# A change to a kernel

A Trainium2 kernel in raw Bass. Each change is traced through the code before it is run; then its result is given, and at the end why.

## The inputs

From the reference program:

~~~python
D_MODEL = 2048
BATCH = 1
SEQ = 512
DEPTH = 2
GRID_W = 64
HEAD_DIM = 128
A_HEADS = 8
A_KV_HEADS = 2
B_HEADS = 4
B_Q_LORA = 512
B_KV_LORA = 256
B_NOPE = 128
B_ROPE = 64
B_V = 128
C_HEADS = 4
WIN_ROWS = 8
WIN_COLS = 16
D_MIX = A_HEADS * HEAD_DIM + B_HEADS * B_V + C_HEADS * HEAD_DIM
Q_BLOCK = 128
ROPE_THETA = 10000.0
NORM_EPS = 1e-6
IN_SPLITS = (
    A_HEADS * HEAD_DIM,
    A_KV_HEADS * HEAD_DIM,
    A_KV_HEADS * HEAD_DIM,
    A_HEADS * HEAD_DIM,
    B_Q_LORA,
    B_KV_LORA,
    B_ROPE,
    B_HEADS * B_V,
    C_HEADS * HEAD_DIM,
    C_HEADS * HEAD_DIM,
    C_HEADS * HEAD_DIM,
    C_HEADS * HEAD_DIM,
)
D_IN = sum(IN_SPLITS)
D_MIX_2 = D_MODEL
EPS = 1e-6
SWA_HEAD_DIM = 64
SWA_HEADS = D_MIX_2 // 2 // SWA_HEAD_DIM
SWA_KV_HEADS = 4
SWA_GROUP = SWA_HEADS // SWA_KV_HEADS
SWA_WIDTH = SWA_HEADS * SWA_HEAD_DIM
SWA_KV_WIDTH = SWA_KV_HEADS * SWA_HEAD_DIM
WINDOW = 128
ROT_DIM = SWA_HEAD_DIM // 4
ROPE_THETA_2 = 500000.0
SG_GROUPS = 8
def setup_inputs(seed=0):
    out = dict(first_inputs(seed))
    for name, value in second_inputs(seed + 1).items():
        if name != "x":
            out[name + "_2"] = value
    return out
def setup_inputs(seed=0):
    import zlib
    import numpy as np
    out = dict(_drawn_inputs(seed))
    spreads = {}
    factors = {'b_mod_2': 4.894,
     'g_post_2': 4.7,
     'swa_sinks_2': 37.338,
     'sg_b_2': 4.845,
     'sg_ln_g_2': 8.0,
     'sg_ln_b_2': 47.18,
     'gla_b_gate_2': 6.691,
     'gla_norm_g_2': 5.774}
    for name, (base, spread) in spreads.items():
        noise = np.random.default_rng([zlib.crc32(name.encode()), seed]).standard_normal(out[name].shape)
        drawn = base * np.exp(spread * noise) if base else spread * noise
        out[name] = __import__('jax').numpy.asarray(drawn.astype(out[name].dtype))
    for name, factor in factors.items():
        out[name] = (out[name] * factor).astype(out[name].dtype)
    return out
~~~

## The kernel

This version passes the check below. Parts that the changes do not touch are left out, as marked.

~~~python
from contextlib import ExitStack
import numpy as np
import concourse.bass as bass
from concourse import mybir
F32 = mybir.dt.float32
F32R = mybir.dt.float32r
I32 = mybir.dt.int32
ALU = mybir.AluOpType
ACT = mybir.ActivationFunctionType
AX = mybir.AxisListType
P = 128
SEQ = 512
TT = SEQ // P
DM = 2048
KC = DM // P
PW = 512
ND = KC // 2
RS, RH = 2, 4
NOUT = DM // PW
NIN, NIN2 = 12, 11
NINS = NIN, NIN2
NP, NP2 = NIN + NOUT, NIN2 + NOUT
EPS = 1e-6
HD = 128
A_H, A_KV, B_H, C_H = 8, 2, 4, 4
B_Q, B_KV, B_NOPE, B_ROPE, B_V = 512, 256, 128, 64, 128
GRID_W = 64
DIN1 = 5952
# ... lines 29 to 35 stand in the diff
RPB_R, RPB_C = 15, 31
RPB_P = 2 * GRID_W - 1
GM = 14
MASKED = -1e30
S_H, S_KV, S_D, ROT = 16, 4, 64, 16
S_SC = S_D ** -0.5
SG_G, SG_C = 8, 64
G_H, G_DK, G_DV, G_RANK, CHUNK = 4, 64, 128, 16, 64
PAIRS = S_H // 2 * TT
LEVELS = 6
# ... lines 46 to 49 left out
    def __init__(self, sem, per, credit=0):
        self.sem, self.per, self.credit = sem, per, credit
        self.made = 0
    def at(self, blk, l, n):
        return l * self.per[blk] + (self.credit + n + (2 * self.per[0] if blk else 0))
    def next(self):
        self.made += 1
        return self.sem
    def now(self, blk, l):
        return self.at(blk, l, self.made)
def tables():
    t = np.arange(SEQ)
    row, col = t // GRID_W, t % GRID_W
# ... lines 63 to 79 left out
def tables_2():
# ... lines 81 to 87 left out
    same = u // CHUNK == t // CHUNK
    sums = np.zeros((P, LEVELS + 2, P), np.float32)
    masks = np.zeros((P, LEVELS + 2, P), np.float32)
    for n in range(LEVELS):
        half = CHUNK >> (n + 1)
# ... lines 93 to 101 left out
def build(nc, io, only_first=False):
    with ExitStack() as ctx:
# ... lines 104 to 121 left out
        Y = sb("Y", [P, TT, DM])
# ... lines 123 to 139 left out
        ss = sb("ss", [P, 64])
# ... lines 141 to 163 left out
        PP, ZQ, ZT, ZK, ZV = 0, 4096, 8192, 10240, 12288
        def view(first, *shape, of=zone):
            size = int(np.prod(shape))
            names = "abcd"[:len(shape)]
            v = of[:, first:first + size]
            if len(shape) == 1:
                return v
            return v.rearrange(f"p ({' '.join(names)}) -> p {' '.join(names)}",
                               **{n: s for n, s in zip(names, shape)})
# ... lines 173 to 177 left out
        bank = [ctx.enter_context(nc.psum_tensor(f"bank{i}", [P, 512], F32)) for i in range(8)]
        LIN, JOB, OUTB, SCORE, TURN = bank[0:4], bank[0:2], bank[2:4], bank[4:6], bank[6:8]
        PAST = [bank[0:2], bank[6:8]]
        LEVEL = [bank[4:6], bank[0:2]]
        XP = bank[4:8]
        PAIR_SCORE, PAIR_TURN, PAIR_OUT, PAIR_JOB = [bank[2:4], bank[4:6]], bank[6], [bank[7], bank[1]], bank[0]
        MSUM = bank[7]
        SIDE = bank[4:6]
        rpb_dram = nc.dram_tensor("rpb_pad", (2 * C_H * RPB_R, RPB_P), F32, kind="Internal").ap()
# ... lines 187 to 190 left out
        def sem(name):
            return ctx.enter_context(nc.semaphore(name))
        def count(name, per1, per2=None, credit=0):
            return Count(sem(name), (per1, per1 if per2 is None else per2), credit)
# ... lines 195 to 223 left out
        prep = count("prep", 15, 18, credit=TT)
# ... lines 225 to 230 left out
        S_READY, LA_READY, SG_READY, QC_READY, Y_READY = 8, 9, 10, 11, 13
# ... lines 232 to 246 left out
        ajob_ev = count("ajob_ev", 0, 17, credit=2)
        ge_done = count("ge_done", 0, 2 + 2 * LEVELS)
        gt_done = count("gt_done", 0, 28)
        gte_done = count("gte_done", 0, 28)
        gs_done = count("gs_done", 0, 28)
# ... lines 252 to 258 stand in the diff
        mod_landed = [count(f"mod_landed{s}", 16 * NIN * KC // 2, 0) for s in range(2)]
        mod_used = count("mod_used", NIN * KC, 0, credit=2)
        mod_sum = count("mod_sum", NIN, 0, credit=1)
        mod_ev = count("mod_ev", NIN, 0, credit=1)
        mod_row = count("mod_row", 16 * NIN, 0, credit=1)
        dve_link = count("dve_link", DVE_LINKS1, DVE_LINKS2)
# ... lines 265 to 271 left out
        g_c = view(ZQ, C_H, GM, GRID_W)
        q_a, kv_a = view(ZQ, TT, A_H * HD), view(ZV, TT, 2 * A_KV * HD)
        qT_a, kT_a = view(ZT, 4, SEQ), view(ZK, A_KV, SEQ)
        cq_b, ckv_b = view(ZQ, TT, B_Q), view(ZV, TT, B_CKV_W)
# ... lines 276 to 288 left out
        def tok(t):
            return slice(t * P, (t + 1) * P)
        def scores_c(h, t):
            return [(qT_c[:, h, tok(t)], kT_c[:, h, :])]
# ... lines 293 to 331 left out
        q_s, kv_s = view(ZQ, TT, S_H * S_D), view(ZV, TT, 2 * S_KV * S_D)
# ... lines 333 to 338 left out
        SINK = 2 * P
        J_KT, J_QT = 1, 3
        def pair_heads(hp):
            return 8 * (hp // 4) + hp % 4, 8 * (hp // 4) + 4 + hp % 4
# ... lines 343 to 346 left out
        u_g, v_g = view(ZQ, TT, PW), view(ZQ + 2048, TT, PW)
# ... lines 348 to 350 left out
        qk_g, vv_g = view(ZV, TT, 2, G_H * G_DK), view(ZK, TT, G_H * G_DV)
        gate_w, gate_b, gla_g = view(PP + 3136, 256), view(PP + 3392, 256), view(PP + 3648, G_DV)
# ... lines 353 to 357 left out
            "p (r t w n) -> p r t w n", r=2, t=2, w=2)
        qkT = view(6656, 2, 4, P, of=late)
        sacc = view(7680, TT, 2, 2 * P, of=late)
        kt_g, qc_g = view(10752, TT, 256, of=late), view(11776, TT, 256, of=late)
# ... lines 362 to 368 stand in the diff
                            qcT[:, 2 * pr:2 * pr + 2, :, :].rearrange("p t h n -> p (t h n)")) for pr in range(2)]
        @block.sync
        def _(sp):
            def double(blk, l, p, j, w, col, width=PW):
                sp.wait_ge(lo_done.sem, lo_done.at(blk, l, p * ND + j + 1 - RS))
                apart(sp)
                src = w[bass.ds(l, 1), 2 * j * P:(2 * j + 2) * P, bass.ds(col, width)]
                sp.dma_start(stage[:, j % RS, :, 0:width], src.rearrange("o (a p) n -> p (o a) n", p=P))\
# ... lines 377 to 380 left out
            def out_panel(blk, l, p, w, first=0, last=ND):
                for j in range(first, last):
                    double(blk, l, p, j, w, (p - NINS[blk]) * PW)
            def spread(dst, src, landed):
                sp.dma_start(dst, src.broadcast_to([P, src.shape[-1]])).then_inc(landed.sem, 16)
            sp.dma_start(rows[0:KC, :], io["c_2"].rearrange("o (k p) -> (o k) p", p=P)).then_inc(boot_dma, 16)
            for t in range(TT):
                sp.dma_start(Y[:, t, :], x_in[:, t, :]).then_inc(boot_x[t], 16)
            sp.wait_ge(boot_pe, 1)
            with sp.Fori(0, 2) as l:
# ... lines 391 to 412 left out
                for n, name in enumerate(("a_q_norm", "a_k_norm")):
                    src = io[name][bass.ds(l, 1), :]
                    sp.dma_start(view(PP + 2560 + n * HD, HD), src.broadcast_to([P, HD])).then_inc(a_in.sem, 16)
# ... lines 416 to 448 left out
            def rows_in(first, src):
                n = src.shape[-1] // P
                sp.dma_start(rows[first:first + n, :], src.rearrange("o (k p) -> (o k) p", p=P)).then_inc(small_in.sem, 16)
            with sp.Fori(0, 2) as l:
# ... lines 453 to 479 left out
                for half in range(2):
                    sp.dma_start(gate_w[half * G_RANK:(half + 1) * G_RANK, :],
# ... lines 482 to 487 left out
                sp.wait_ge(gelu_dve.sem, gelu_dve.at(1, l, 4))
                apart(sp)
                sp.dma_start(gmasks, io["gla_masks"]).then_inc(gla_in.sem, 16)
                sp.dma_start(gsum, io["gla_sums"]).then_inc(gla_in.sem, 16)
                for j in range(ND):
                    double(1, l, 10, j, io["w_in_2"], 3 * PW + SU0)
                out_panel(1, l, NIN2, io["w_out_2"], 0, LEAD)
                sp.wait_ge(prep.sem, prep.at(1, l, Y_READY + 1))
                apart(sp)
                spread(view(ZT, DM), mod_dram[one, 2 * DM:3 * DM], gain_in)
                spread(view(ZV, DM), io["b_mod_2"][one, 2 * DM:3 * DM], gain_in)
                spread(view(ZK, DM), io["g_post_2"][one, :], gain_in)
                out_panel(1, l, NIN2, io["w_out_2"], LEAD)
                sp.wait_ge(x_saved.sem, x_saved.at(1, l, 16 * TT))
                apart(sp)
                sp.dma_start(xs, x_dram).then_inc(end_in.sem, 16)
                with sp.Fori(NIN2 + 1, NP2) as p:
                    out_panel(1, l, p, io["w_out_2"])
# ... lines 506 to 508 left out
        def _(pe):
            def panel(blk, l, p, width=PW, src=None, n0=0, row=None, between=None):
                if src is not None:
                    for k in range(4):
                        turns(blk, l, n0, k, src)
                for j in range(ND):
                    pe.wait_ge(lo_done.sem, lo_done.at(blk, l, p * ND + j + 1))
                    for a in range(2):
                        k = 2 * j + a
                        hi_w, lo_w = whi[:, j % RH, a, 0:width], wlo[:, j % RH, a, 0:width]
                        if src is not None:
                            pe.wait_ge(xp_free.sem, xp_free.at(blk, l, n0 + k + 1))
                            if k + 4 < KC:
                                turns(blk, l, n0, k + 4, src)
                        for t in range(TT):
                            if k == 0:
                                pe.wait_ge(lin_free[t].sem, lin_free[t].at(blk, l, p))
                            out = LIN[t][:, 0:width]
                            hi_x, lo_x = act_hi[:, k, tok(t)], act_lo[:, k, tok(t)]
                            pe.matmul(out, hi_x, lo_w, start=(k == 0), stop=False)
                            pe.matmul(out, hi_x, hi_w, start=False, stop=False)
                            mm = pe.matmul(out, lo_x, hi_w, start=False, stop=(k == KC - 1))
                            if k == KC - 1:
                                mm.then_inc(lin_done.sem, 1)
                    if j < ND - 1:
                        mm.then_inc(w_used.sem, 1)
                    if j == 0 and row is not None:
                        mod_row_sum(l, row)
# ... lines 537 to 542 stand in the diff
                for t in range(TT):
                    tr = pe.transpose(XP[k % 4][:, tok(t)], src[:, t, tok(k)], ident[:, :])
                tr.then_inc(xp_done.sem, 1)
            def job(blk, l, n, jb):
# ... lines 547 to 549 left out
                if kind == "turn":
                    for t, src in enumerate(parts):
                        mm = pe.transpose(JOB[n % 2][0:width, t * src.shape[0]:(t + 1) * src.shape[0]], src,
                                          ident[0:src.shape[0], 0:src.shape[0]])
                else:
                    for r, (lhs, rhs) in enumerate(parts):
                        mm = pe.matmul(JOB[n % 2][0:lhs.shape[-1], 0:width], lhs, rhs, start=(r == 0), stop=(r == len(parts) - 1))
                mm.then_inc(job_done.sem, 1)
            def score(blk, l, br, i):
# ... lines 559 to 561 left out
                for r, (lhs, rhs) in enumerate(parts):
                    mm = pe.matmul(SCORE[u % 2][:, 0:P * len(range(TT))], lhs, rhs, start=(r == 0),
                                   stop=(r == len(parts) - 1))
                mm.then_inc(score_done.sem, 1)
            def turn(blk, l, br, i):
# ... lines 567 to 569 left out
                for kt in range(len(range(TT))):
                    mm = pe.transpose(TURN[u % 2][:, tok(kt)], probs[:, u % 4, tok(kt)], ident[:, :])
                mm.then_inc(turn_done.sem, 1)
            def pv(blk, l, br, i):
# ... lines 574 to 577 left out
                for n, kt in enumerate(tiles):
                    mm = pe.matmul(OUTB[u % 2][:, 0:HD], probsT[:, u % 4, tok(n)], br["v"](i // 4, kt),
                                   start=(n == 0), stop=(n == len(tiles) - 1))
                mm.then_inc(pv_done.sem, 1)
# ... lines 582 to 609 left out
            with pe.Fori(0, 2) as l:
# ... lines 611 to 630 left out
                pe.wait_ge(prep.sem, prep.at(0, l, A_READY + 1))
# ... lines 632 to 666 left out
            def pair_job(l, n):
# ... lines 668 to 670 left out
                for t in range(TT):
                    mm = pe.transpose(PAIR_JOB[:, tok(t)], x[:, t, tok(c)], ident[:, :])
                mm.then_inc(job_done.sem, 1)
            def pair_score(l, i):
                hp, n = i // 4, i % 4
# ... lines 676 to 678 left out
                for e in range(2):
                    half = slice(e * S_D, (e + 1) * S_D)
                    mm = pe.matmul(PAIR_SCORE[i % 2][e][:, SINK - w:SINK], qT_p[half, hp % 4, tok(n)],
                                   kT_p[half, hp // 4, ks[0] * P:(ks[-1] + 1) * P], start=True, stop=True)
                mm.then_inc(score_done.sem, 1)
            def pair_turn(l, i):
# ... lines 685 to 687 left out
                for e in range(2):
                    for x in range(nk):
                        c = SINK - (nk - x) * P
                        mm = pe.transpose(PAIR_TURN[:, tok(e * nk + x)], probs_p[:, i % 3, e, c:c + P], ident[:, :])
                mm.then_inc(turn_done.sem, 1)
            def pair_pv(l, i):
# ... lines 694 to 696 left out
                for e, h in enumerate(pair_heads(i // 4)):
                    v = (S_KV + h // 4) * S_D
                    c = e * S_D
                    for x, kt in enumerate(ks):
                        mm = pe.matmul(PAIR_OUT[i % 2][:, c:c + S_D], probsT_p[:, i % 4, tok(e * len(ks) + x)], kv_s[:, kt, v:v + S_D],
                                       start=(x == 0), stop=(x == len(ks) - 1))
                mm.then_inc(pv_done.sem, 1)
            def swa(l):
                for n in range(J_KT, J_QT + 1):
                    pair_job(l, n)
                for i in range(PAIRS + 3):
                    if i % 4 == 0 and i < PAIRS:
                        hp = i // 4
# ... lines 710 to 719 left out
            def ajob(l, n, parts):
                pe.wait_ge(ajob_ev.sem, ajob_ev.at(1, l, n + 1 - 2))
                for lhs, rhs, c, w in parts:
                    mm = pe.matmul(OUTB[n % 2][:, c:c + w], lhs, rhs, start=True, stop=True)
# ... lines 724 to 726 left out
            def level_turns(l, g, level, t):
# ... lines 728 to 732 left out
                for w in range(2):
                    for hp in range(2):
                        src = qk_g[:, t, w, tok(hp)] if level == LEVELS else qke[:, s % 2, t % 2, w, tok(hp)]
                        mm = pe.transpose(TURN[g % 2][:, tok(2 * w + hp)], src, ident[:, :])
                mm.then_inc(gt_done.sem, 1)
            def level_scores(l, g):
# ... lines 739 to 743 left out
                for hp in range(2):
                    for e in range(2):
                        half = slice(e * G_DK, (e + 1) * G_DK)
                        mm = pe.matmul(LEVEL[g % 2][e][:, tok(hp)], qkT[half, g % 2, 2 + hp, :], qkT[half, g % 2, hp, :],
                                       start=True, stop=True)
                mm.then_inc(gs_done.sem, 1)
            def rank_sums(l, j):
# ... lines 751 to 753 left out
                for k in (2 * j, 2 * j + 1):
# ... lines 755 to 758 left out
                    mm = pe.matmul(out[0:G_RANK, :], cgw_hl[:, k, 0, :], act_lo[:, k, :], start=False, stop=False)
                    if k == KC - 1:
                        both().then_inc(job_done.sem, 1)
            def gate_sums(l):
                pe.wait_ge(job_ev.sem, job_ev.at(1, l, J_CG + 1))
                pe.wait_ge(sg_in.sem, sg_in.at(1, l, 112))
                for pr in range(2):
                    apart(pe)
                    for i in range(2):
                        mm = pe.matmul(SIDE[(J_GATE + pr) % 2][:, i * 256:(i + 1) * 256], cgT[0:2 * G_RANK, tok(2 * pr + i)],
                                       gate_w[0:2 * G_RANK, :], start=True, stop=True)
                    mm.then_inc(job_done.sem, 1)
            def spatial(l, j):
                if j == 3:
                    pe.wait_ge(job_ev.sem, job_ev.at(1, l, J_SGT))
                    for n in range(2):
                        apart(pe)
                        for i in range(4):
                            mm = pe.transpose(SIDE[(J_SGT + n) % 2][:, tok(i)], sg_wt[:, 4 * n + i, :], ident[:, :])
                        mm.then_inc(job_done.sem, 1)
                if j in (5, 6):
                    if j == 5:
                        pe.wait_ge(prep.sem, prep.at(1, l, SG_READY + 1))
                    for n in (2 * j - 10, 2 * j - 9):
                        pe.wait_ge(job_ev.sem, job_ev.at(1, l, max(J_SG, J_SG + n + 1 - 2)))
                        apart(pe)
                        for i in range(2):
                            g = 2 * n + i
                            mm = pe.matmul(SIDE[(J_SG + n) % 2][:, i * 256:(i + 1) * 256], sg_wT[:, g, :],
                                           v_g[:, :, g * SG_C:(g + 1) * SG_C], start=True, stop=True)
                        mm.then_inc(job_done.sem, 1)
            def gla(l):
                pe.wait_ge(job_ev.sem, job_ev.at(1, l, 20))
                pe.wait_ge(gla_in.sem, gla_in.at(1, l, 32))
                pe.wait_ge(prep.sem, prep.at(1, l, LA_READY + 1))
                for n_, (level, pr) in enumerate(((CUM, 0), (CUM, 1), (TAIL, 0), (TAIL, 1))):
                    decay_sums(l, n_, level, pr)
                ajob(l, 4, [(la[:, t, tok(hp)], gsum[:, CUM, CHUNK - 1:P:CHUNK], hp * 8 + 2 * t, 2)
                            for hp in range(2) for t in range(TT)])
                for pr in range(2):
                    pe.wait_ge(prep.sem, prep.at(1, l, QC_READY + pr + 1))
                    job(1, l, 20 + pr, JOBS_QC[pr])
                pe.wait_ge(ge_done.sem, ge_done.at(1, l, 2))
                for c in range(7):
                    t, half = c // 2, slice(c % 2 * CHUNK, (c % 2 + 1) * CHUNK)
                    pe.wait_ge(job_ev.sem, job_ev.at(1, l, 22 + c + 1 - 2))
                    apart(pe)
                    for hp in range(2):
                        for e in range(2):
                            h = 2 * hp + e
                            mm = pe.matmul(JOB[c % 2][e * G_DK:(e + 1) * G_DK, tok(hp)],
                                           kt_g[half, t, h * G_DK:(h + 1) * G_DK], vv_g[half, t, tok(h)],
                                           start=True, stop=True)
                    mm.then_inc(job_done.sem, 1)
# ... lines 813 to 815 left out
                for g in range(len(order) + 1):
# ... lines 817 to 820 left out
                            k = pr * LEVELS + level + 2
                            if level < LEVELS and k < 2 * LEVELS:
                                decay_sums(l, 5 + k, k % LEVELS, k // LEVELS)
                    if g >= 1:
# ... lines 825 to 844 stand in the diff
                job(1, l, 0, turn_job([rows[0:88, :]], P, None))
                pe.wait_ge(job_ev.sem, job_ev.at(1, l, 1))
                panel(1, l, 0, src=xs)
                apart(pe)
# ... lines 849 to 851 left out
                pe.wait_ge(prep.sem, prep.at(1, l, S_READY + 1))
                swa(l)
                apart(pe)
                panel(1, l, 7, between=lambda j: rank_sums(l, j))
                panel(1, l, 8, between=lambda j: gate_sums(l) if j == 4 else None)
                panel(1, l, 9)
# ... lines 858 to 864 stand in the diff
                    panel(1, l, p)
        @block.scalar
        def _(act):
            def split_hi(blk, l, p, j, width=PW):
# ... lines 869 to 871 left out
                act.activation(whi[:, j % RH, :, 0:width], stage[:, j % RS, :, 0:width], ACT.Copy)\
                   .then_inc(hi_done.sem, 1)
            def panel(blk, l, p, take, width=PW, after=True, next_width=PW, between=None, turned=None, row=None):
                if turned:
                    for k in range(2 * LEAD):
                        turned(k)
                for j in range(LEAD, ND):
                    split_hi(blk, l, p, j, width)
                    if turned:
                        turned(2 * j)
                        turned(2 * j + 1)
                    if between:
                        between(j)
                if after:
                    for j in range(LEAD):
                        split_hi(blk, l, p + 1, j, next_width)
                if row is not None:
# ... lines 889 to 891 left out
            def take_copy(dst, width=PW, blk=0):
                def go(l, p):
                    for t in (0, 2):
                        act.wait_ge(lin_done.sem, lin_done.at(blk, l, p * TT + t + 1))
                        act.activation(dst(t, p), LIN[t][:, 0:width], ACT.Copy).then_inc(lin_free[t].sem, 1)
# ... lines 897 to 914 left out
            def mod_row_out(l, p):
                act.wait_ge(mod_sum.sem, mod_sum.at(0, l, p + 1))
                act.wait_ge(mod_row.sem, mod_row.at(0, l, 16 * p))
                act.activation(mrow[:, :], MSUM[0:1, :], ACT.Copy).then_inc(mod_ev.sem, 1)
# ... lines 919 to 922 left out
            def square_sums(blk, l):
                for t in range(TT):
                    act.wait_ge(prep.sem, prep.at(blk, l, t + 1 - TT))
                    if blk == 0:
                        act.wait_ge(boot_x[t], 16)
                    act.dma_start(x_dram[:, t, :], Y[:, t, :]).then_inc(x_saved.sem, 16)
                    act.activation(xs[:, t, :], Y[:, t, :], ACT.Square, accum_out=ss[:, t:t + 1])\
                       .then_inc(sq_done.sem, 1)
            def turned_hi(blk, l, n0, scale):
                def go(k):
                    act.wait_ge(xp_done.sem, xp_done.at(blk, l, n0 + k + 1))
                    s = scale if isinstance(scale, float) else scale[:, k:k + 1]
                    act.activation(act_hi[:, k, :], XP[k % 4][:, :], ACT.Copy, scale=s).then_inc(xp_hi.sem, 1)
                return go
# ... lines 937 to 968 left out
            def pair_exp(l, i):
                w = P * len(keys_of(i % 4))
                act.wait_ge(turn_done.sem, turn_done.at(1, l, i + 1 - 3))
                for e in range(2):
                    act.wait_ge(max_done.sem, max_done.at(1, l, 2 * i + e + 1))
                    ins = act.activation(probs_p[:, i % 3, e, SINK - w:SINK + 1], PAIR_SCORE[i % 2][e][:, SINK - w:SINK + 1],
# ... lines 975 to 988 left out
            def out_panel(blk, l, p, after, turned=None, row=None):
                panel(blk, l, p, None, after=after, turned=turned, row=row)
                for t in range(TT):
                    act.wait_ge(sq_done.sem, sq_done.at(blk, l, TT + (p - NINS[blk]) * TT + t - 1))
                    act.wait_ge(lin_done.sem, lin_done.at(blk, l, p * TT + t + 1))
                    act.activation((mprod, junk)[t % 2][:, :], LIN[t][:, :], ACT.Square,
                                   accum_out=ss[:, bass.ds(TT + t * NOUT + p - NINS[blk], 1)]).then_inc(sq_done.sem, 1)
# ... lines 996 to 1035 left out
            def gelu_between(l):
                def go(j):
# ... lines 1038 to 1044 left out
                    if j % 2 == 0:
                        act.activation(gelu_tmp, x.rearrange("p t n -> p (t n)"), ACT.Square).then_inc(gelu_act.sem, 1)
# ... lines 1047 to 1049 left out
            def take_decays(l, n, dst):
                act.wait_ge(ajob_done.sem, ajob_done.at(1, l, n + 1))
                act.activation(dst, OUTB[n % 2][:, 0:512], ACT.Exp).then_inc(ajob_ev.sem, 1)
            def rank_high(l):
                def go(j):
                    if j == 3:
                        act.wait_ge(cg_in.sem, cg_in.at(1, l, 16))
                        act.activation(cgw_hl[:, :, 0, :], cgw[:, :, :], ACT.Copy).then_inc(cg_hi.sem, 1)
# ... lines 1058 to 1066 left out
            def gla(l):
                for n in range(4):
                    if n >= 2:
                        act.wait_ge(prep.sem, prep.at(1, l, QC_READY + n + 1 - 2))
                    take_decays(l, n, eg[:, n % 2, :, :].rearrange("p t n -> p (t n)"))
                act.wait_ge(ajob_done.sem, ajob_done.at(1, l, 5))
                act.activation(decay[:, :, :].rearrange("p h c -> p (h c)"), OUTB[0][:, 0:16], ACT.Exp).then_inc(ajob_ev.sem, 1)
# ... lines 1074 to 1078 left out
                for g in range(4 * (LEVELS + 1)):
# ... lines 1080 to 1082 left out
                    act.activation(qkT[:, g % 2, :, :].rearrange("p w n -> p (w n)"), TURN[g % 2][:, :], ACT.Copy)\
# ... lines 1084 to 1088 left out
            with act.Fori(0, 2) as l:
                square_sums(1, l)
                for j in range(LEAD):
                    split_hi(1, l, 0, j)
                act.wait_ge(prep.sem, prep.at(1, l, XS_READY + 1))
                panel(1, l, 0, take_queries(0), turned=turned_mod(l))
# ... lines 1095 to 1098 left out
                act.wait_ge(sink_in.sem, sink_in.at(1, l, 16))
                swa(l)
                panel(1, l, 7, take_copy(lambda t, p: u_g[:, t, :], blk=1))
                panel(1, l, 8, take_copy(lambda t, p: v_g[:, t, :], blk=1), between=soft_between(l))
# ... lines 1103 to 1109 stand in the diff
            for t in range(TT):
                act.wait_ge(prep.sem, prep.at(1, 2, t + 1 - TT))
                act.dma_start(x_dram[:, t, :], Y[:, t, :]).then_inc(x_saved.sem, 16)
        @block.vector
        def _(dve):
# ... lines 1115 to 1121 left out
            def mod_pair(l, q, i):
                for k in (2 * i, 2 * i + 1):
# ... lines 1124 to 1130 left out
                    else:
                        dve.wait_ge(mod_used.sem, mod_used.at(0, l, m))
                        apart(dve)
                        dve.scalar_tensor_tensor(out=macc[:, :], in0=wmod[:, k % 2, :], scalar=csil[:, k:k + 1],
                                                 in1=macc[:, :], op0=ALU.mult, op1=ALU.add).then_inc(mod_used.sem, 1)
            def panel(blk, l, p, take, width=PW, after=True, next_width=PW, between=None, turned=None, mod=None):
                if turned:
                    for k in range(2 * LEAD):
                        turned(k)
                for j in range(LEAD, ND):
                    split_lo(blk, l, p, j, width)
                    if turned:
# ... lines 1143 to 1155 left out
            def take_copy(dst, width=PW, blk=0):
                def go(l, p):
                    for t in (1, 3):
                        dve.wait_ge(lin_done.sem, lin_done.at(blk, l, p * TT + t + 1))
                        dve.tensor_copy(dst(t, p), LIN[t][:, 0:width]).then_inc(lin_free[t].sem, 1)
                return go
            def take_queries(panel_of):
                def go(l, p):
                    for t in (1, 3):
                        dve.wait_ge(lin_done.sem, lin_done.at(1, l, p * TT + t + 1))
                        dve.tensor_copy(by_pairs(q_s[:, t, panel_of * PW:(panel_of + 1) * PW]),
                                        LIN[t][:, :].rearrange("p (g r d) -> p g r d", g=2, r=4)).then_inc(lin_free[t].sem, 1)
# ... lines 1168 to 1176 left out
            def rsqrt(blk, l, n, width):
                v, y, a = (nv[:, i, 0:n] for i in range(3))
                dve.wait_ge(dve_link.sem, dve_link.now(blk, l))
                dve.tensor_scalar(v, ss[:, 0:n], 1.0 / width, EPS, ALU.mult, ALU.add).then_inc(dve_link.next(), 1)
# ... lines 1181 to 1183 left out
                dve.tensor_scalar(y.bitcast(I32), a.bitcast(I32), -1, 0x5F3759DF, ALU.mult, ALU.add).then_inc(dve_link.next(), 1)
                for i in range(3):
# ... lines 1186 to 1191 left out
                    dve.scalar_tensor_tensor(out=out, in0=a, scalar=1.5, in1=y, op0=ALU.add, op1=ALU.mult).then_inc(dve_link.next(), 1)
                dve.wait_ge(dve_link.sem, dve_link.now(blk, l))
            def normalise(blk, l):
# ... lines 1195 to 1197 left out
                for cols_ in (slice(0, DM // 2), slice(DM // 2, DM)):
                    for t in range(TT):
                        dve.tensor_scalar(xs[:, t, cols_], Y[:, t, cols_], rs[:, t:t + 1], None, ALU.mult)\
                           .then_inc(prep.sem, 1)
# ... lines 1202 to 1217 left out
            def take_job(blk, l, n, jb):
                kind, parts, width, dst, scale = jb
                dve.wait_ge(job_done.sem, job_done.at(blk, l, n + 1))
                if kind == "turn":
                    src = JOB[n % 2][0:width, 0:sum(s.shape[0] for s in parts)]
                else:
                    src = JOB[n % 2][:, 0:width]
# ... lines 1225 to 1262 left out
            def out_panel(blk, l, p, after, between=None, turned=None, mod=None):
                panel(blk, l, p, None, after=after, between=between, turned=turned, mod=mod)
                for t in range(TT):
                    dve.wait_ge(sq_done.sem, sq_done.at(blk, l, TT + (p - NINS[blk]) * TT + t + 1))
                    dve.tensor_tensor(Y[:, t, bass.ds((p - NINS[blk]) * PW, PW)], LIN[t][:, :],
                                      zone[:, bass.ds(ZT + (p - NINS[blk]) * PW, PW)], ALU.mult).then_inc(lin_free[t].sem, 1)
# ... lines 1269 to 1483 left out
            def pair_finish(l, i):
# ... lines 1485 to 1488 left out
                for e, h in enumerate(pair_heads(i // 4)):
                    y = Y[:, n, h * S_D:(h + 1) * S_D]
                    c = e * S_D
                    ins = dve.scalar_tensor_tensor(out=y, in0=PAIR_OUT[i % 2][:, c:c + S_D], scalar=ri[:, i % 4, e:e + 1], in1=y,
# ... lines 1493 to 1600 left out
            def spatial(l, n):
                dve.wait_ge(job_done.sem, job_done.at(1, l, J_SG + n + 1))
                for i in range(2):
                    g = 2 * n + i
                    tmp = view(PP + (n % 2) * PW + i * 256, TT, SG_C)
                    src = SIDE[(J_SG + n) % 2][:, i * 256:(i + 1) * 256].rearrange("p (t c) -> p t c", t=TT)
                    ins = dve.scalar_tensor_tensor(out=tmp, in0=src, scalar=bias_c[:, g:g + 1],
# ... lines 1608 to 1610 left out
                    else:
                        ins.then_inc(dve_link.next(), 1)
# ... lines 1613 to 1625 left out
            def gates_between(l):
                def go(j):
# ... lines 1628 to 1630 left out
                    if j == 6:
                        for pr in range(2):
                            dve.wait_ge(job_done.sem, job_done.at(1, l, J_GATE + pr + 1))
                            dve.tensor_tensor(lg[:, pr * 512:(pr + 1) * 512].rearrange("p (t n) -> p t n", t=2),
                                              SIDE[(J_GATE + pr) % 2][:, :].rearrange("p (t n) -> p t n", t=2),
                                              over(gate_b, 2), ALU.add).then_inc(job_ev.sem, 1)
# ... lines 1637 to 1640 left out
            def gla(l):
                for n in range(2):
                    dve.wait_ge(ajob_ev.sem, ajob_ev.at(1, l, n + 1))
                    dve.tensor_tensor(qc_g[:, 2 * n:2 * n + 2, :], qk_g[:, 2 * n:2 * n + 2, 0, :], eg[:, n % 2, :, :],
                                      ALU.mult).then_inc(prep.sem, 1)
                for n in range(2):
                    dve.wait_ge(ajob_ev.sem, ajob_ev.at(1, l, 2 + n + 1))
# ... lines 1648 to 1651 left out
                dve.wait_ge(ajob_ev.sem, ajob_ev.at(1, l, 5))
                dve.memset(state[:, 0, :, :], 0.0).then_inc(dve_link.next(), 1)
                for c in range(7):
# ... lines 1655 to 1661 left out
                    for hp in range(2):
                        ins = dve.scalar_tensor_tensor(out=state[:, c + 1, hp, :], in0=state[:, c, hp, :],
                                                       scalar=decay[:, hp, c:c + 1], in1=JOB[c % 2][:, tok(hp)],
                                                       op0=ALU.mult, op1=ALU.add)
                        if hp == 0:
                            ins.then_inc(dve_link.next(), 1)
                        else:
                            ins.then_inc(job_ev.sem, 1)
                def decayed(k):
                    pr, level = k // LEVELS, k % LEVELS
                    s = pr * (LEVELS + 1) + level
                    dve.wait_ge(ajob_ev.sem, ajob_ev.at(1, l, 5 + k + 1))
                    if s >= 2:
                        dve.wait_ge(gt_done.sem, gt_done.at(1, l, 2 * (s - 1)))
                    for i in range(2):
                        ins = dve.tensor_tensor(qke[:, s % 2, i, :, :], qk_g[:, 2 * pr + i, :, :],
                                                over(eg[:, k % 2, i, :], 2), ALU.mult)
                        if i == 0:
                            ins.then_inc(dve_link.next(), 1)
                        else:
                            ins.then_inc(ge_done.sem, 1)
                decayed(0)
                for g in range(4 * (LEVELS + 1)):
# ... lines 1685 to 1691 left out
                    for e in range(2):
                        dst = sacc[:, t, e, :].rearrange("p (h n) -> p h n", h=2)
                        s = LEVEL[g % 2][e][:, 0:256].rearrange("p (h n) -> p h n", h=2)
                        mask = over(gmasks[:, level, :], 2)
                        if level == 0:
                            ins = dve.tensor_tensor(dst, s, mask, ALU.mult)
                        else:
                            if e == 0:
                                apart(dve)
                            ins = dve.copy_predicated(dst, mask.bitcast(I32), s)
                        if e == 0:
# ... lines 1703 to 1727 stand in the diff
                                                   op0=ALU.mult, op1=ALU.mult)
                    if n < TT * G_H - 1:
                        ins.then_inc(dve_link.next(), 1)
                    else:
                        ins.then_inc(prep.sem, 1)
            with dve.Fori(0, 2) as l:
# ... lines 1734 to 1737 left out
                dve.tensor_tensor(cols[:, 32:48], cols[:, 32:48], cols[:, 64:80], ALU.add).then_inc(dve_link.next(), 1)
                dve.tensor_tensor(cols[:, 16:32], cols[:, 16:32], cols[:, 48:64], ALU.add).then_inc(dve_link.next(), 1)
                dve.tensor_scalar(bias_c[:, :], cols[:, 80:88], 0.5, None, ALU.mult).then_inc(dve_link.next(), 1)
                dve.wait_ge(dve_link.sem, dve_link.now(1, l))
                dve.scalar_tensor_tensor(out=cols[:, 0:16], in0=cols[:, 32:48], scalar=1.0, in1=cols[:, 0:16],
                                         op0=ALU.add, op1=ALU.mult).then_inc(dve_link.next(), 1)
                normalise(1, l)
                for j in range(LEAD):
                    split_lo(1, l, 0, j)
                panel(1, l, 0, take_queries(0), turned=turned_mod(l))
# ... lines 1748 to 1758 left out
                panel(1, l, 8, take_copy(lambda t, p: v_g[:, t, :], blk=1), between=gates_between(l))
                panel(1, l, 9, take_copy(lambda t, p: view(ZV, TT, PW)[:, t, :], blk=1), between=gelu_between(l))
                panel(1, l, 10, take_copy(lambda t, p: vv_g[:, t, :], blk=1), between=norm_between(l))
                for t in range(TT):
# ... lines 1763 to 1768 stand in the diff
                        dve.tensor_tensor(g, g, view(ZV, DM), ALU.add).then_inc(dve_link.next(), 1)
                        dve.wait_ge(dve_link.sem, dve_link.now(1, l))
                        dve.tensor_tensor(g, g, view(ZK, DM), ALU.mult).then_inc(dve_link.next(), 1)
                        dve.wait_ge(dve_link.sem, dve_link.now(1, l))
                out_panel(1, l, NIN2, True, gains, turned=turned_lo(1, l, KC, 0.5))
                with dve.Fori(NIN2 + 1, NP2 - 1) as p:
                    out_panel(1, l, p, True)
                out_panel(1, l, NP2 - 1, False)
                residual(1, l)
                assert dve_link.made == DVE_LINKS2, dve_link.made
        @block.gpsimd
        def _(pool):
# ... lines 1781 to 1789 left out
            def mod_loads(l, p):
                for k in range(KC):
                    pool.wait_ge(mod_used.sem, mod_used.at(0, l, p * KC + k + 1 - 2))
                    apart(pool)
                    src = io["w_mod_2"][bass.ds(l, 1), k * P:(k + 1) * P, bass.ds(p * PW, PW)]
                    pool.dma_start(wmod[:, k % 2, :], src.rearrange("o p n -> (o p) n"))\
                        .then_inc(mod_landed[k % 2].sem, 16)
            def bias_tiles(l):
                for h in range(C_H):
                    for rr in range(2):
                        src = bass.AP(tensor=rpb_dram.tensor,
# ... lines 1801 to 1816 left out
def kernel(**inputs):
# ... lines 1818 to 1822 left out
    band, freq, sums, masks = tables_2()
    arrays |= {"rope_a": rope_a, "rope_b": rope_b, "near_mask": near, "band": band, "freq": freq,
               "gla_sums": sums, "gla_masks": masks}
    io = {name: nc.dram_tensor(f"in_{name}", a.shape, mybir.dt.from_np(a.dtype), kind="ExternalInput").ap()
          for name, a in arrays.items()}
    io["out"] = nc.dram_tensor("out_0", (1, SEQ, DM), F32, kind="ExternalOutput").ap()
# ... lines 1829 to 1831 left out
~~~

## The check

Each version is built for the chip and then run in the instruction-level simulator with its race detector on. The run must end, and the outputs must be finite and agree with the reference within bounds. A version can fail by a data race, a semaphore race, a deadlock, NaN or inf, wrong values, a read of memory that it has not written, or a refusal by the build. The simulator fills memory that was never written with NaN and refuses most reads of bytes that still belong to an earlier tile. The race detector takes semaphore waits and drains, with what follows from them, as order. Queue order serves between TensorE's matmuls and transposes, except in the row-tile case below; on another engine it does not order a compute instruction's write after an earlier compute instruction's read, whatever the distance. It also counts as data races, when nothing orders them, two engines on one PSUM bank and 32-partition quadrant, reads included; two matmuls from different row tiles of one tiling mode into one bank and quadrant; and two Pool instructions in which different Q7 cores both read or both write the same 16 partitions, the cores being counted from each operand's start partition. A wait on an engine's compute instruction covers its earlier compute instructions. Most reads of SBUF or PSUM bytes last written under another tensor's name are refused, padding included.

## Change 1, to the kernel above

~~~diff
--- before.py
+++ after.py
@@ -29,7 +29,7 @@
 A_Q0, B_CQ0, B_CKV0, B_G0, C_Q0 = 0, 2560, 3072, 3392, 3904
 B_CKV_W = B_KV + B_ROPE
 LEAD = 2
-DVE_LINKS1, DVE_LINKS2 = 236, 301
+DVE_LINKS1, DVE_LINKS2 = 236, 293
 SC_A, SC_B, SC_C = HD ** -0.5, (B_NOPE + B_ROPE) ** -0.5, HD ** -0.5
 Y_B, Y_C = 1024, 1536
 UNITS = 64
@@ -252,7 +252,7 @@
         gm_done = count("gm_done", 0, 28)
         go_done = count("go_done", 0, TT)
         go_free = count("go_free", 0, TT)
-        go_copied = count("go_copied", 0, TT)
+        go_sq = count("go_sq", 0, TT)
         end_in = count("end_in", 16, 16)
         gain_in = count("gain_in", 16, 16 * 3)
         x_saved = count("x_saved", 16 * TT)
@@ -362,7 +362,7 @@
         qcT = view(12800, TT, 2, P, of=late)
         state = view(13824, 8, 2, P, of=late)
         og = view(ZQ, TT, G_H, G_DV)
-        osq = view(ZQ + 2048, G_H, G_DV)
+        osq = view(ZQ + 2048, TT, G_H, G_DV)
         turn_tmp = view(ZT, 2, SEQ)
         J_CG, J_GATE, J_SGT, J_SG = 11, 12, 14, 16
         JOBS_QC = [turn_job([qc_g[:, 2 * pr + i, tok(hp)] for i in range(2) for hp in range(2)], P,
@@ -537,6 +537,8 @@
                     if between:
                         between(j)
             def turns(blk, l, n0, k, src):
+                if src is Y and blk == 1 and k == Y_C // P:
+                    pe.wait_ge(prep.sem, prep.at(1, l, Y_READY + 1))
                 if src is xs and k % (KC // 2) == 0:
                     pe.wait_ge(prep.sem, prep.at(blk, l, XS_READY + (2 * k // KC + 1) * TT))
                 pe.wait_ge(xp_free.sem, xp_free.at(blk, l, n0 + k + 1 - 4))
@@ -825,20 +827,19 @@
                         level_scores(l, g - 1)
                 pe.wait_ge(gm_done.sem, gm_done.at(1, l, 28))
                 pe.wait_ge(job_ev.sem, job_ev.at(1, l, 29))
+                pe.wait_ge(ajob_ev.sem, ajob_ev.at(1, l, 17))
                 for t in range(TT):
-                    if t >= 2:
-                        pe.wait_ge(go_free.sem, go_free.at(1, l, t + 1 - 2))
                     apart(pe)
                     for h in range(G_H):
                         hp, e = h // 2, h % 2
+                        pe.matmul(LIN[t][:, tok(h)], sacc[:, t, e, tok(hp)], vv_g[:, t, tok(h)], start=True, stop=False)
                         for half in range(2):
                             c = 2 * t + half
-                            pe.matmul(PAST[t % 2][e][half * CHUNK:(half + 1) * CHUNK, tok(hp)],
-                                      qcT[e * G_DK:(e + 1) * G_DK, t, hp, half * CHUNK:(half + 1) * CHUNK],
-                                      state[e * G_DK:(e + 1) * G_DK, c, hp, :], start=True, stop=True)
-                        mm = pe.matmul(OUTB[t % 2][:, tok(h)], sacc[:, t, e, tok(hp)], vv_g[:, t, tok(h)],
-                                       start=True, stop=True)
+                            mm = pe.matmul(LIN[t][half * CHUNK:(half + 1) * CHUNK, tok(h)],
+                                           qcT[e * G_DK:(e + 1) * G_DK, t, hp, half * CHUNK:(half + 1) * CHUNK],
+                                           state[e * G_DK:(e + 1) * G_DK, c, hp, :], start=False, stop=True)
                     mm.then_inc(go_done.sem, 1)
+                pe.wait_ge(go_free.sem, go_free.at(1, l, TT))
             with pe.Fori(0, 2) as l:
                 pe.wait_ge(small_in.sem, small_in.at(1, l, 96))
                 pe.wait_ge(lin_free[0].sem, lin_free[0].at(1, l, 0))
@@ -858,7 +859,6 @@
                 panel(1, l, 10, between=lambda j: spatial(l, j))
                 banks_free(l, NIN2, 1)
                 gla(l)
-                pe.wait_ge(prep.sem, prep.at(1, l, Y_READY + 1))
                 panel(1, l, NIN2, src=Y, n0=KC)
                 apart(pe)
                 with pe.Fori(NIN2 + 1, NP2) as p:
@@ -1103,7 +1103,17 @@
                 panel(1, l, 9, take_copy(lambda t, p: view(ZV, TT, PW)[:, t, :], blk=1), between=gelu_between(l))
                 panel(1, l, 10, take_copy(lambda t, p: vv_g[:, t, :], blk=1))
                 gla(l)
-                out_panel(1, l, NIN2, True, turned=turned_hi(1, l, KC, 0.5))
+                for t in range(TT):
+                    act.wait_ge(go_done.sem, go_done.at(1, l, t + 1))
+                    act.activation(og[:, t, :, :].rearrange("p h v -> p (h v)"), LIN[t][:, :], ACT.Copy).then_inc(go_free.sem, 1)
+                high = turned_hi(1, l, KC, 0.5)
+                def high_then_squares(k):
+                    high(k)
+                    if k == 2 * LEAD - 1:
+                        for t in range(TT):
+                            act.wait_ge(go_free.sem, go_free.at(1, l, t + 1))
+                            act.activation(osq[:, t, :, :], og[:, t, :, :], ACT.Square).then_inc(go_sq.sem, 1)
+                out_panel(1, l, NIN2, True, turned=high_then_squares)
                 with act.Fori(NIN2 + 1, NP2 - 1) as p:
                     out_panel(1, l, p, True)
                 out_panel(1, l, NP2 - 1, False)
@@ -1703,25 +1713,13 @@
                             ins.then_inc(dve_link.next(), 1)
                         else:
                             ins.then_inc(gm_done.sem, 1)
+            def gla_roots(l):
                 for t in range(TT):
-                    dve.wait_ge(go_done.sem, go_done.at(1, l, t + 1))
-                    dve.tensor_copy(og[:, t, :, :], OUTB[t % 2][:, :].rearrange("p (h v) -> p h v", h=G_H))\
-                       .then_inc(go_copied.sem, 1)
-                    dve.wait_ge(go_copied.sem, go_copied.at(1, l, t + 1))
-                    for e in range(2):
-                        half = og[:, t, :, :].rearrange("p (h e) v -> p h e v", e=2)[:, :, e, :]
-                        ins = dve.tensor_tensor(half, half, PAST[t % 2][e][:, 0:256].rearrange("p (h v) -> p h v", h=2), ALU.add)
-                        if e == 0:
-                            ins.then_inc(dve_link.next(), 1)
-                        else:
-                            ins.then_inc(go_free.sem, 1)
-                    dve.wait_ge(go_free.sem, go_free.at(1, l, t + 1))
-                    dve.wait_ge(dve_link.sem, dve_link.now(1, l))
-                    dve.tensor_tensor(osq, og[:, t, :, :], og[:, t, :, :], ALU.mult).then_inc(dve_link.next(), 1)
-                    dve.wait_ge(dve_link.sem, dve_link.now(1, l))
-                    dve.tensor_reduce(ss[:, t * G_H:(t + 1) * G_H], osq, AX.X, ALU.add).then_inc(dve_link.next(), 1)
+                    dve.wait_ge(go_sq.sem, go_sq.at(1, l, t + 1))
+                    dve.tensor_reduce(ss[:, t * G_H:(t + 1) * G_H], osq[:, t, :, :], AX.X, ALU.add).then_inc(dve_link.next(), 1)
                 rsqrt(1, l, TT * G_H, G_DV * G_DK)
-                for n in range(TT * G_H):
+            def gla_gated(l, ts):
+                for n in range(ts[0] * G_H, (ts[-1] + 1) * G_H):
                     t, h = n // G_H, n % G_H
                     y = Y[:, t, Y_C + h * G_DV:Y_C + (h + 1) * G_DV]
                     ins = dve.scalar_tensor_tensor(out=y, in0=og[:, t, h, :], scalar=rs[:, n:n + 1], in1=y,
@@ -1763,6 +1761,10 @@
                     dve.wait_ge(lin_free[t].sem, lin_free[t].at(1, l, NIN2))
                 gla(l)
                 def gains(j):
+                    if j == 2:
+                        gla_roots(l)
+                    elif j in (3, 4):
+                        gla_gated(l, (2 * j - 6, 2 * j - 5))
                     if j == ND - 1:
                         g = view(ZT, DM)
                         dve.wait_ge(gain_in.sem, gain_in.at(1, l, 48))
~~~

### Trace

**Step 1, the hunks.**
- Constants: `DVE_LINKS2` 301 → 293.
- Semaphores: `go_copied` becomes `go_sq`, 4 per layer.
- `osq` grows to `TT, G_H, G_DV`, zone 6144 to 8191.
- `turns`: for `Y` in block 1, `k == 12` waits for `prep` at `Y_READY + 1`.
- PE `gla`: a wait for `ajob_ev` 17; `sacc` and `qcT` products all go to `LIN[t]`; `PAST` and `OUTB` are dropped here; a closing wait for `go_free` 4.
- PE layer loop: the `Y_READY + 1` wait before panel `NIN2` is removed.
- ACT: copies `LIN[t]` to `og`, squares into `osq` after `high(3)`.
- DVE: the copy, add and square go; `gla_roots` and `gla_gated` appear.
- DVE `gains`: `j == 2` calls the roots, `j` 3 and 4 call the gating. The sync queue is not touched.

**Step 2, link count.** Removed per `t`: one link for `e == 0`, one for the square, one for the reduce, so 12. Added: one reduce per `t`, so 4. The net is -8, and 301 - 8 = 293. The 15 links of the gating are the same in two calls of 8 products each, since n = 15 alone goes to `prep`. The assertion holds.

**Step 3, `osq` space.** `ZQ + 2048` is 6144; 4·4·128 = 2048 elements end at 8192 = `ZT`. That is the old `v_g`. Its last readers are the spatial matmuls of panel 10. ACT writes after `go_done`, and PE's `go_done` follows those matmuls on its queue. `og` covers `u_g`, whose use ends in DVE work before the `job_ev` 29 that PE waits for. Closed.

**Step 4, accumulation in `LIN[t]`.** For h = 0 the `sacc` matmul has `start=True` and writes columns 0 to 127 on 128 partitions. The Trainium skill's PSUM page says this clears the bank's bits over the written quadrants and sets those of its columns. The two halves with `start=False` then add. For h = 1 the next start clears bits bank-wide, but h = 0 is complete and its data stay. The last trip, t = 3, h = 3, is the same. Values come out as the old sum.

**Step 5, row tiles.** Is there a conflict now that e = 0 and e = 1 share one bank? For h = 0 the operand `qcT[e * G_DK:...]` starts at partition 0, for h = 1 at 64, and both write `LIN[t]` in the same quadrants. Before, `PAST[t % 2][e]` kept them apart. Between them now stands h = 1's `sacc` matmul, K = 128, which is not of the 64-row mode. The check names row tiles "of one tiling mode"; each half is followed on the queue by a full-array matmul before the other row tile begins. So order passes through the full matmul if the queue order counts between modes. This stays a possible fault, not a certain one.

**Step 6, PSUM hand-over into `LIN`.** `LIN` is banks 0 to 3. `JOB` readers are covered by `job_ev` 29, `OUTB` (2, 3) by the new `ajob_ev` 17, and `LEVEL[1]` (0, 1) by `gm_done` 28. ACT's copy waits for `go_done` t + 1. Panel `NIN2` starts after `go_free` 4. `XP` banks 4 to 7: `gm_done` 28 covers `LEVEL[0]`, and the scores it depends on follow the reads of `TURN`. Closed for the printed lines.

**Step 7, early transposes of `Y`.** For k = 0 to 11 columns 0 to 1535 are read. The attention and spatial results there are DVE writes earlier than the `job_ev` 29 that PE has waited for. Columns from 1536 wait for `prep` in `turns`, k = 12. k = 13 to 15 follow on the queue. Closed.

**Step 8, PE and DVE around k = 12.** `turns(12)` is issued at k = 8, j = 4. DVE's j = 4 trip needs transposes 8 and 9, issued at k = 4 and 5, and PE's weights for j = 4, split at its start. Then `gla_gated` of (2, 3) posts `prep`. Between these two engines alone there is no cycle. ACT's squares need only `go_free`, its own copies.

**Step 9, who else waits for `Y_READY + 1`.** The sync queue reads:
`out_panel(1, l, NIN2, io["w_out_2"], 0, LEAD)`, then `sp.wait_ge(prep.sem, prep.at(1, l, Y_READY + 1))`, the three `spread` loads, then `out_panel(1, l, NIN2, io["w_out_2"], LEAD)`.
With `LEAD = 2`, only weight pairs j = 0 and 1 of panel 11 are loaded before the wait. Pairs 2 to 7 come after it. At l = 0 the wait is for 4 + 14 = 18 (plus the offset of block 1).

Who makes that increment? The 8 of `normalise`, then 8, 9, 10, 11 and 12 by index, then index 13: the n = 15 instruction of `gla_gated`. The four of `residual` come last, which makes 18 in all. So only `gla_gated(l, (2, 3))`, now called from `gains(4)`, meets it.

**Step 10, walking DVE there.** Panel 10 with `after=True` has split j = 0 and 1 of panel 11. `out_panel(1, l, NIN2, ...)` runs `turned(0..3)`, then the loop `for j in range(LEAD, ND)` begins with `split_lo(blk, l, p, 2, width)`. That reads stage slot 0, pair 2, whose `dma_start` sync has not issued. `split_lo`'s inner waits are left out, but it takes the low part of `stage` against `whi`, and ACT's `split_hi` for j = 2 needs the same pair. Even if `gains(2)` ran ahead of its split, `gains(4)` still lies behind the splits of 2 and 3.

Earlier the gating ran inside `gla(l)`, before this panel, so sync's wait was met. Now sync waits for `gla_gated`, which waits for the split of pair 2, which waits for sync. PE stops after j = 1, at `lo_done` for j = 2. ACT finishes its squares at k = 3 and stops at `split_hi` for j = 2. No other engine posts `prep`.

Can stage hold stale data that lets the split pass? The landed semaphore counts each load, so the value for pair 2 cannot be reached by pairs 0 and 1.

**Step 11, the rest.** `ss[:, 0:16]` is read by `rsqrt` in panel 11, and ACT writes `ss` only after `lin_done` of that panel, later than the DVE reads. The loads into ZT, ZV and ZK stay behind `prep`, so they add no race.

**Step 12, weighing.** The cycle of sync, DVE and ACT is met on every schedule in the first trip of block 1's layer loop. The row-tile sharing of `LIN[t]` comes earlier in time but is only possible, since a full-array matmul separates the tiles. The forecast is a hang on `prep` at `Y_READY + 1`.

Verdict before the run: it deadlocks (chance of passing: 4 in 100).

### Result

The version failed with a data race.

~~~text
PsumBankConflict: PSUM bank conflict (core 0): PE WRITE(bank0) and the earlier PE WRITE(bank0) both use PSUM bank 0, partitions 0-31, and nothing orders them: the earlier instruction is PE instruction #10798 and engine PE is only synchronized with PE instructions through #10796. PSUM collision: two Tensor Engine matmuls from different row tiles (stationary operands at SBUF partitions 0 and 64, tiling mode 64x64) write the same PSUM bank quadrant (partitions 0-63 and 0-63) without ordering. The PE array runs different row tiles of one tiling mode concurrently; on trn2 this is NRT error 1004 (PSUM_COLLISION) at 4 or more fp32 columns per matmul and silently wrong sums at 1-2 columns.
Prior Instruction I-8652 :  PE Matmult out=[dt.float32@bank0_set:[[512, 64], [1, 128]]] in=[dt.float32@late_51_set+13824:[[16384, 64], [1, 128]], dt.float32@late_51_set+12800:[[16384, 64], [1, 64]]] start_tensor_calc=False stop_tensor_calc=True tile_size=(64, 64) tile_position=(0, 0) 
Current Instruction I-8655 :  PE Matmult out=[dt.float32@bank0_set+128:[[512, 64], [1, 128]]] in=[dt.float32@late_51_set+1062400:[[16384, 64], [1, 128]], dt.float32@late_51_set+1061376:[[16384, 64], [1, 64]]] start_tensor_calc=False stop_tensor_calc=True tile_size=(64, 64) tile_position=(64, 0) 
~~~

## Trying a fix

Step 5: I-8652 (h = 0, row tile 0) and I-8655 (h = 1, row tile 64) write `bank0`; the intervening `sacc` matmul is not accepted as order by the check. Each `e` needs its own bank; pairing `t` fits four. Steps 9 and 10's hang is mended too: load pairs 0 to 4 first.

~~~diff
--- before.py
+++ after.py
@@ -492,5 +492,5 @@
                 for j in range(ND):
                     double(1, l, 10, j, io["w_in_2"], 3 * PW + SU0)
-                out_panel(1, l, NIN2, io["w_out_2"], 0, LEAD)
+                out_panel(1, l, NIN2, io["w_out_2"], 0, 5)
                 sp.wait_ge(prep.sem, prep.at(1, l, Y_READY + 1))
                 apart(sp)
@@ -498,5 +498,5 @@
                 spread(view(ZV, DM), io["b_mod_2"][one, 2 * DM:3 * DM], gain_in)
                 spread(view(ZK, DM), io["g_post_2"][one, :], gain_in)
-                out_panel(1, l, NIN2, io["w_out_2"], LEAD)
+                out_panel(1, l, NIN2, io["w_out_2"], 5)
                 sp.wait_ge(x_saved.sem, x_saved.at(1, l, 16 * TT))
                 apart(sp)
@@ -833,8 +833,9 @@
                     for h in range(G_H):
                         hp, e = h // 2, h % 2
-                        pe.matmul(LIN[t][:, tok(h)], sacc[:, t, e, tok(hp)], vv_g[:, t, tok(h)], start=True, stop=False)
+                        out, oc = LIN[t // 2 * 2 + e], tok(t % 2 * 2 + hp)
+                        pe.matmul(out[:, oc], sacc[:, t, e, tok(hp)], vv_g[:, t, tok(h)], start=True, stop=False)
                         for half in range(2):
                             c = 2 * t + half
-                            mm = pe.matmul(LIN[t][half * CHUNK:(half + 1) * CHUNK, tok(h)],
+                            mm = pe.matmul(out[half * CHUNK:(half + 1) * CHUNK, oc],
                                            qcT[e * G_DK:(e + 1) * G_DK, t, hp, half * CHUNK:(half + 1) * CHUNK],
                                            state[e * G_DK:(e + 1) * G_DK, c, hp, :], start=False, stop=True)
@@ -1105,6 +1106,7 @@
                 gla(l)
                 for t in range(TT):
-                    act.wait_ge(go_done.sem, go_done.at(1, l, t + 1))
-                    act.activation(og[:, t, :, :].rearrange("p h v -> p (h v)"), LIN[t][:, :], ACT.Copy).then_inc(go_free.sem, 1)
+                    act.wait_ge(go_done.sem, go_done.at(1, l, t // 2 * 2 + 2))
+                    act.activation(view(ZQ, 2 * TT, 2, G_DV)[:, t // 2 * 4:t // 2 * 4 + 4, t % 2, :],
+                                   LIN[t][:, :].rearrange("p (n v) -> p n v", n=4), ACT.Copy).then_inc(go_free.sem, 1)
                 high = turned_hi(1, l, KC, 0.5)
                 def high_then_squares(k):
@@ -1112,5 +1114,5 @@
                     if k == 2 * LEAD - 1:
                         for t in range(TT):
-                            act.wait_ge(go_free.sem, go_free.at(1, l, t + 1))
+                            act.wait_ge(go_free.sem, go_free.at(1, l, TT))
                             act.activation(osq[:, t, :, :], og[:, t, :, :], ACT.Square).then_inc(go_sq.sem, 1)
                 out_panel(1, l, NIN2, True, turned=high_then_squares)
~~~

Banks 0 and 2 now take only row tile 0, banks 1 and 3 only row tile 64. ACT reads a pair of banks after both its tokens' tiles are done, while PE writes the other pair. Five weight pairs let DVE reach `gains(4)`, which posts `prep` before `gain_in` is needed at j = 7. Counts stay 4 and 293. The risks are the interleaved destination view, left-out waits in the splits and a hidden hazard behind the moved gating. Chance of passing: 77 in 100.

The patched version passed the check.

The run confirms that the patched version passes; it was not run on a chip. The patch cures the bank conflict. The hang was never seen, and neither hunk was tested alone. "Banks 0 and 2 now take only row tile 0" holds for the 64x64 products: the full-array `sacc` products write all four banks. ACT's first copies now wait for t = 1, and its squares for all four copies. By the printed lines, loading all eight weight pairs before sync's wait would mend the hang too; that was not run.

## Why change 1 failed

The deciding rule is in the check and the message: queue order does not order different row tiles of one tiling mode in one bank and quadrant. Before the change, `PAST[t % 2][e]` gave each `e` its own bank, with `go_free` guarding reuse after two trips.

The PSUM page of the Trainium skill calls such writes a hardware error and leaves the synchronization to software. Whether this pair would overlap on a chip with the full-array product between them was not run, so chip harm is unclear.

The trace in hindsight. Step 5 found the pair, then rested on "each half is followed on the queue by a full-array matmul" and called the fault "possible". Step 12 repeated this. That a matmul of another mode orders its neighbours was assumed. The check says queue order serves "except in the row-tile case below", and no wait stands inside the h loop; `apart(pe)` is called once per t, before it. The conflict was therefore certain at t = 0, h = 1, before panel `NIN2`.

The second fault, in steps 9 and 10, is supported by the printed lines, but the run stopped before it, so the hang was not seen. In the patched version pairs 0 to 4 are issued before sync's wait.

Step 9's wait value in full is 4 + 14 + 2·15 = 48 at l = 0.

To carry over. When products from different row tiles of one tiling mode, such as K = 64 operands starting at partitions 0 and 64, are merged into one PSUM bank and quadrant, look for a wait or drain between the two row tiles; another matmul between them is not accepted as order by the check.
